# A change to a kernel

A Trainium2 kernel in raw Bass for eight cores. Each change is traced through the code before it is run; then its result is given, and at the end why.

## The inputs

From the reference program:

~~~python
D_MODEL = 1024
BATCH = 4
SEQ = 4096
DEPTH = 1
PLE_DIM = 256
HEAD_DIM = 64
DILATED_CFG = ((128, 1), (512, 4), (2048, 16))
N_GROUPS = 3
HEADS_PER_GROUP = 8
ATT_HEADS = N_GROUPS * HEADS_PER_GROUP
ATT_QKV = ATT_HEADS * HEAD_DIM
ATT_OUT = HEADS_PER_GROUP * HEAD_DIM
ROT_DIM = HEAD_DIM // 4
ROPE_THETA = 500000.0
GLA_HEADS = 4
GLA_DK = 128
GLA_DV = 256
GLA_KEY = GLA_HEADS * GLA_DK
GLA_VAL = GLA_HEADS * GLA_DV
GLA_GATE_RANK = 16
GLA_TAU = 16.0
GLA_CHUNK = 64
EPS = 1e-6
IN_SPLITS = (ATT_QKV, ATT_QKV, ATT_QKV, ATT_OUT,
             GLA_KEY, GLA_KEY, GLA_VAL, GLA_GATE_RANK, GLA_VAL,
             D_MODEL, D_MODEL)
IN_COLS = sum(IN_SPLITS)
def setup_inputs(seed: int = 0) -> dict:
    key = jax.random.key(seed)
    ks = jax.random.split(key, 18)
    f32 = jnp.float32
    def nrm(k, shape, fan_in):
        return jax.random.normal(k, shape, f32) * (fan_in ** -0.5)
    def gain(k, shape):
        return 1.0 + 0.1 * jax.random.normal(k, shape, f32)
    return {
        "x": jax.random.normal(ks[0], (BATCH, SEQ, D_MODEL), f32),
        "p": jax.random.normal(ks[1], (DEPTH, BATCH, SEQ, PLE_DIM), f32),
        "positions": jnp.broadcast_to(jnp.arange(SEQ, dtype=jnp.int32), (BATCH, SEQ)),
        "norm_g": gain(ks[2], (DEPTH, D_MODEL)),
        "w_in": nrm(ks[3], (DEPTH, D_MODEL, IN_COLS), D_MODEL),
        "qk_norm_q": gain(ks[4], (DEPTH, HEAD_DIM)),
        "qk_norm_k": gain(ks[5], (DEPTH, HEAD_DIM)),
        "gla_gate_w2": nrm(ks[6], (DEPTH, GLA_GATE_RANK, GLA_KEY), GLA_GATE_RANK),
        "gla_gate_b": 0.1 * jax.random.normal(ks[7], (DEPTH, GLA_KEY), f32),
        "gla_norm_g": gain(ks[8], (DEPTH, GLA_DV)),
        "w_att_proj": nrm(ks[9], (DEPTH, ATT_OUT, D_MODEL), ATT_OUT),
        "w_gla_proj": nrm(ks[10], (DEPTH, GLA_VAL, D_MODEL), GLA_VAL),
        "w_out": nrm(ks[11], (DEPTH, D_MODEL, D_MODEL), D_MODEL),
        "ple_norm_g": gain(ks[12], (DEPTH, D_MODEL)),
        "w_ple_gate": nrm(ks[13], (DEPTH, D_MODEL, D_MODEL), D_MODEL),
        "w_ple": nrm(ks[14], (DEPTH, PLE_DIM, D_MODEL), PLE_DIM),
    }
~~~

## The kernel

This version passes the check below. Parts that the changes do not touch are left out, as marked.

~~~python
import numpy as np
import ml_dtypes
import concourse.bass as bass
import concourse.mybir as mybir
from concourse.bass_utils import run_bass_kernel_spmd
F32 = mybir.dt.float32
BF16 = mybir.dt.bfloat16
I32 = mybir.dt.int32
AF = mybir.ActivationFunctionType
ALU = mybir.AluOpType
AX = mybir.AxisListType
NPBF = ml_dtypes.bfloat16
D = 1024
T = 2048
NT = T // 128
EPS = 1e-6
C_QA, C_KA, C_VA, C_ZA, C_QG, C_KG, C_VG, C_GLR, C_ZG, C_GA, C_GB = (
# ... lines 18 to 37 left out
        self.d, self.gidx, self.r, self.B, self.halo = d, gidx, r, B, halo
        self.n = n
        self.m = m
        self.L0 = r + d * 128 * B
        self.J = B - 16 // d
        self.kt, self.vt, self.qt = tile, tile + 1, tile + 2
        self.prev_halo = False
def _schedule():
    blocks, NB = _blocks()
    groups, n, m, tile = [], 0, 0, 0
    for gidx, (d, gi) in enumerate(GROUPS):
        lst = []
        for (r, B, halo, bid) in blocks[d]:
# ... lines 51 to 59 left out
GRP, NB = _schedule()
ALLB = [b for g in GRP for b in g]
NTILE = ALLB[-1].qt + 1
OWN_THROUGH = [sum(1 for b in ALLB[:i + 1] if not b.halo) for i in range(NB)]
FREED_BY = {}
for _b in ALLB:
    FREED_BY[_b.kt] = ("k_free", _b.n + 1)
    FREED_BY[_b.vt] = ("v_free", _b.n + 1)
    if not _b.halo:
        FREED_BY[_b.qt] = ("q_free", _b.m + 1)
# ... lines 70 to 78 left out
def group_columns(g):
    if g < 2:
        gi = GROUPS[g + 1][1]
# ... lines 82 to 87 stand in the diff
        self.count = 0
        self.dram(nc)
        self.sbuf()
        self.banks = [nc.alloc_psum_tensor("bank%d" % i, [128, 512], F32).ap() for i in range(8)]
        self.bankb = [b.bitcast(BF16) for b in self.banks]
# ... lines 93 to 95 left out
        self.xs = din("xs", [4096, D], F32)
# ... lines 97 to 99 left out
        self.cbf_d = din("cbf", [128, 13 * 128], BF16)
        self.trif_d = din("trif", [128, 128], F32)
        self.ng_d = din("ng", [128, D], F32)
        self.png_d = din("png", [128, D], F32)
        self.gq_d = din("gqb", [128, 64], F32)
        self.gk_d = din("gkb", [128, 64], F32)
        self.gqk_d = din("gqk", [128, 2], F32)
        self.gn_d = din("gnb", [128, 256], F32)
        self.w2_d = din("w2aug", [32, 512], F32)
# ... lines 109 to 118 left out
    def alloc(self, name, shape, dt):
        nbytes = int(np.prod(shape[1:])) * (4 if dt in (F32, I32) else 2)
        off = (self.top + 63) // 64 * 64
        self.top = off + nbytes
        assert self.top <= 229344, ("SBUF overflow", self.top)
        self.count += 1
        return self.nc.alloc_sbuf_tensor_at("%s_%d" % (name, self.count), list(shape), dt, offset=off).ap()
    def ring(self, name, n, shape, dt):
        return [self.alloc(name, shape, dt) for _ in range(n)]
    def sbuf(self):
        self.top = 16512
        self.cbf = self.alloc("cbf", [128, 13 * 128], BF16)
# ... lines 131 to 135 left out
        self.trif = self.alloc("trif", [128, 128], F32)
        self.gqb = self.alloc("gqb", [128, 64], F32)
        self.gkb = self.alloc("gkb", [128, 64], F32)
        self.gnb = self.alloc("gnb", [128, 256], F32)
        self.w2aug = self.alloc("w2aug", [32, 512], F32)
        self.gqk = self.alloc("gqk", [128, 2], F32)
        self.gprod = self.alloc("gprod", [128, 1], F32)
        end = self.top
        self.top = dead
        self.pTb = [self.alloc("pTb", [128, T], BF16)]
        assert self.top <= end
        self.top = end
# ... lines 148 to 152 left out
        self.wbuf = self.ring("wbuf", 2, [128, 8, 1536], BF16)
# ... lines 154 to 162 left out
        self.top = base
# ... lines 164 to 179 left out
    def sbuf_gla(self, tables, base):
# ... lines 181 to 184 left out
        self.ktT = [second[:, 8192 + k * 512:8192 + (k + 1) * 512] for k in range(8)]
        self.Wvg = self.uaT.rearrange("p c t -> p (c t)").rearrange("p (c n) -> p c n", c=8)
        self.top = tables
        self.xg = [first[:, k * 1024:(k + 1) * 1024] for k in range(12)] + self.ring("xg", 4, [128, D], BF16)
        self.xt = self.ring("xt", 2, [128, D], F32)
        assert self.top <= base
        self.top = base
        self.ef = self.ring("ef", 2, [128, 512], F32)
# ... lines 193 to 195 left out
        self.ktk4 = self.ring("ktk", 2, [128, 4, 4, 128], BF16)
        self.Wgl = self.alloc("Wgl", [128, 8, 16], BF16)
# ... lines 198 to 204 stand in the diff
        am = self.alloc("am", [128, 2, 512], BF16)
        ubst = self.alloc("ubst", [128, 2, 8, 128], BF16)
# ... lines 207 to 213 stand in the diff
        self.vg = [vg[:, k] for k in range(2)]
# ... lines 215 to 221 stand in the diff
        self.kd4 = [x.rearrange("p (i f) -> p i f", f=512) for x in flats]
        self.kd = [[k[:, i] for i in range(4)] for k in self.kd4]
        self.xt += [ubst.rearrange("p a c t -> p (a c t)").bitcast(F32), self.U.rearrange("p h e -> p (h e)")]
        self.top = self.xbase + 24576
# ... lines 226 to 229 left out
        self.angr = self.ring("angr", 2, [128, NB, 8], F32)
        self.kf = self.alloc("kf", [128, NB, 8], F32)
        self.sinT = self.alloc("sinT", [128, NB, 8], F32)
# ... lines 233 to 240 stand in the diff
    def sbuf_merge(self, base, limit):
        self.Wzg = self.wbuf[1][:, :, 0:1024]
        self.Wza = self.wbuf[1][:, :, 1024:1536]
        self.ubT = self.hTh.rearrange("p c t -> p (c t)").rearrange("p (j c t) -> p j c t", c=8, t=128)
        self.top = base
# ... lines 246 to 251 stand in the diff
        self.top = limit
        self.yT = self.alloc("yT", [128, 8, T], BF16)
# ... lines 254 to 259 left out
    def sbuf_final(self, base, limit):
        first = self.hTo.rearrange("p c t -> p (c t)").bitcast(F32)
        second = self.hTh.rearrange("p c t -> p (c t)").bitcast(F32)
        self.x1 = [(first if J < 8 else second)[:, (J % 8) * 1024:(J % 8 + 1) * 1024] for J in range(NT)]
        third = self.uaT.rearrange("p c t -> p (c t)")
        self.top = base
# ... lines 266 to 284 stand in the diff
    "gtab", "rot", "tr", "kT", "qT", "scores", "ex", "pv", "pvA_out", "pvB_out", "rl", "uab", "ua_tr", "ua", "gprod",
# ... lines 286 to 294 left out
def sp_program(nc, m, s):
# ... lines 296 to 325 stand in the diff
    sp.dma_start(out=m.invt, in_=m.invf).then_inc(s["pos_in"], 16)
def sp_attention(nc, m, s):
    sp = nc.sync
    last = GRP[2][0]
    for i, a, b, c, e in iterations():
# ... lines 331 to 347 left out
        if c is not None and c.d != 1:
            sp.wait_ge(s["pvA_out"], c.m + 1)
            sp.wait_ge(s["pvB_out"], c.m + 1)
            row0 = (512 * c.J + c.r) if c.d == 4 else c.r
            sp.dma_start(out=m.scr[c.d][row0:row0 + 127 * c.d + 1:c.d, :],
                         in_=m.ost[c.m % 3].rearrange("p b e -> p (b e)")).then_inc(s["st_out%d" % (c.m % 3)], 16)
# ... lines 354 to 361 stand in the diff
            sp.wait_ge(s["x1"], 2 * (J - 2))
        sp.dma_start(out=m.xt5[J % 3], in_=m.xs[T + J * 128:T + (J + 1) * 128, :]).then_inc(s["xr_in%d" % (J % 3)], 16)
def pe_program(nc, m, s):
# ... lines 365 to 367 left out
    pe_merge(nc, m, s)
# ... lines 369 to 389 stand in the diff
            pe.wait_ge(s["kT"], b.n)
        if b.m >= 1:
            pe.wait_ge(s["qT"], b.m)
        if b.d == 1 and b.J >= 3:
            pe.wait_ge(s["ua"], b.J - 2)
        pe.wait_ge(s["rot"], b.n + 1)
        for w in range(1 if b.halo else 2):
            flat = m.kqn[b.n % 3][:, w].rearrange("p h e -> p (h e)")
            for c in range(4):
                t = pe.transpose(out=pvw[:, w, c, :], in_=flat[:, c * 128:(c + 1) * 128], identity=m.ident)
        t.then_inc(s["tr"], 1)
# ... lines 401 to 435 left out
        J = b.J
# ... lines 437 to 447 left out
        bank = m.banks[6 + st]
# ... lines 449 to 461 left out
    def gla_last():
        pe.wait_ge(s["ubb"], 64)
        pe.wait_ge(s["vg"], 32)
        pe.wait_ge(s["U"], 60)
        uv = m.bankb[3].rearrange("p (c t) -> p c t", t=128)
        for c in range(8):
            t = pe.transpose(out=uv[:, c, :], in_=m.ubb[1][:, c * 128:(c + 1) * 128], identity=m.ident)
        t.then_inc(s["ub_ps"], 1)
    for i, a, b, c, e in iterations():
        if i == 2:
            pe.wait_ge(s["ubT"], 16)
        if i == 3:
            pe.wait_ge(s["v_one"], 7)
            pe.wait_ge(s["am"], 16)
        if i in GROUP_START[1:3]:
            pe.wait_ge(s["w2_in%d" % (GROUP_START.index(i) - 1)], 96)
        if c is not None:
# ... lines 479 to 486 stand in the diff
            if c.d == 1:
                others(c, 0)
# ... lines 489 to 505 stand in the diff
                pe.wait_ge(s["k_free"], NB)
                pe.wait_ge(s["v_free"], NB)
                pe.wait_ge(s["q_free"], 48)
            z_product(nc, m, s, i - NB)
def unit_tokens(m, u):
    src, b = (m.hTh, 3 - u // 4) if u < 16 else (m.hTo, (u - 16) // 4)
    return [src[:, c, b * 512:(b + 1) * 512] for c in range(8)]
def unit_tile(u):
# ... lines 514 to 525 stand in the diff
    def gate_rows(g, bank):
        if g >= 6:
            pe.wait_ge(s["ktT"], 4 * g)
        hT_wait(pe, s, min(4 * g + 4, 32))
        hs = unit_tokens(m, 4 * g)
        for c in range(8):
            mm = pe.matmul(bank[0:16, :], lhsT=m.Wgl[:, c, :], rhs=hs[c], start=(c == 0), stop=(c == 7))
# ... lines 533 to 540 left out
        pe.matmul(m.banks[0], lhsT=m.w2aug[:, h * 128:(h + 1) * 128], rhs=m.glr, start=True, stop=True).then_inc(
            s["lgt_ps"], 1)
    def k_proj(u):
        h = u % 4
        bank = m.banks[(1, 3)[u % 2] if u < 16 else 1]
        if u >= 17:
            pe.wait_ge(s["ktT"], u)
        elif u >= 2:
            pe.wait_ge(s["ktT"], u - 1)
        if u >= 20 and u % 4 == 0:
            pe.wait_ge(s["glr"], u // 4 + 1)
        if u == 0:
            pe.wait_ge(s["wk_in"], 64)
        hs = unit_tokens(m, u)
        for c in range(8):
            mm = pe.matmul(bank, lhsT=m.Wkg[:, c, h * 128:(h + 1) * 128], rhs=hs[c], start=(c == 0), stop=(c == 7))
        mm.then_inc(s["k_ps"], 1)
    def q_proj(u):
        h = u % 4
        bank = m.banks[3 if u < 20 else 0]
# ... lines 561 to 568 left out
        for c in range(8):
            mm = pe.matmul(bank, lhsT=m.Wqg[:, c, h * 128:(h + 1) * 128], rhs=hs[c], start=(c == 0), stop=(c == 7))
        mm.then_inc(s["q_ps"], 1)
    def k_transposes(u):
        bank = (2, 5)[u % 2] if u < 16 else 2
        tv = m.bankb[bank][:, 0:512].rearrange("p (i t) -> p i t", t=128)
        pe.wait_ge(s["ktT"], u + 1)
        if u >= 17:
# ... lines 577 to 582 stand in the diff
        t.then_inc(s["kt_ps"], 1)
# ... lines 584 to 589 stand in the diff
            it, i = 3 - k // 4, k % 4
            mm = pe.matmul(m.banks[6 + c % 2], lhsT=m.xg[k][:, c * 128:(c + 1) * 128], rhs=m.kd[it][i],
                           start=(k == 0), stop=(k == 15))
        mm.then_inc(s["gt_ps"], 1)
    def halo_state(c):
# ... lines 595 to 597 left out
        for h in range(4):
            mm = pe.matmul(m.banks[4 + h // 2][:, (h % 2) * 256:(h % 2 + 1) * 256], lhsT=m.GT[c % 2][:, h * 128:(h + 1) * 128],
# ... lines 600 to 636 left out
    def outputs(j):
# ... lines 638 to 640 left out
        for hp in range(2):
# ... lines 642 to 645 left out
            for hh in range(2):
# ... lines 647 to 653 left out
                mm = pe.matmul(reg, lhsT=m.am[j % 2][:, h, :], rhs=m.vg[j % 2][:, h * 256:(h + 1) * 256],
                               start=False, stop=True)
            mm.then_inc(s["o_ps"], 1)
# ... lines 657 to 685 stand in the diff
        if x >= 1:
            logits(u)
        if x == 0:
# ... lines 689 to 698 stand in the diff
            k_transposes(u - 1)
    halo_state(7)
    k_transposes(19)
    for j in range(16):
# ... lines 703 to 711 left out
        if j < 12:
            logits(u)
# ... lines 714 to 719 stand in the diff
        if j >= 1:
            out_transposes(j - 1)
Z_TILES = [(tg, which, fc) for tg in range(4) for which, n in (("g", 8), ("a", 4)) for fc in range(n)]
def z_product(nc, m, s, k):
    pe = nc.tensor
    tg, which, fc = Z_TILES[k]
    W = m.Wzg if which == "g" else m.Wza
    if k >= 8:
        pe.wait_ge(s["sz"], k - 7)
    for c in range(8):
        mm = pe.matmul(m.banks[k % 8], lhsT=W[:, c, fc * 128:(fc + 1) * 128],
                       rhs=m.hTo[:, c, tg * 512:(tg + 1) * 512], start=(c == 0), stop=(c == 7))
    mm.then_inc(s["z_ps"], 1)
def pe_z(nc, m, s):
# ... lines 734 to 737 left out
    for k in range(3, 48):
# ... lines 739 to 747 stand in the diff
            pe.wait_ge(s["m_in%d" % (fc % 3)], 64 * (fc // 3 + 1))
        B = [m.banks[(4 * it + k) % 8] for k in range(4)]
# ... lines 750 to 766 left out
def pe_final(nc, m, s):
# ... lines 768 to 770 left out
    def out_proj(J):
        for half in range(2):
            if J >= 2:
                pe.wait_ge(s["x1"], 2 * (J - 2) + half + 1)
            for c in range(8):
                mm = pe.matmul(m.banks[2 * (J % 2) + half], lhsT=m.yT[:, c, J * 128:(J + 1) * 128],
                               rhs=m.Wo[:, c, half * 512:(half + 1) * 512], start=(c == 0), stop=(c == 7))
            mm.then_inc(s["o_mm"], 1)
    def transposes(J):
        pe.wait_ge(s["xm"], J + 1)
        if J >= 2:
            pe.wait_ge(s["xnT"], J - 1)
        tv = m.bankb[4 + J % 2].rearrange("p (c t) -> p c t", t=128)
        for c in range(8):
            t = pe.transpose(out=tv[:, c, :], in_=m.xn5[J % 2][:, c * 128:(c + 1) * 128], identity=m.ident)
        t.then_inc(s["f_tr"], 1)
    def ple(J):
        for half in range(2):
            if J >= 2:
                pe.wait_ge(s["sg5m"], 2 * (J - 2) + half + 1)
            for c in range(2):
                mm = pe.matmul(m.banks[4 * (J % 2) + half], lhsT=m.pTb[c][:, J * 128:(J + 1) * 128],
                               rhs=m.Wpl[:, c, half * 512:(half + 1) * 512], start=(c == 0), stop=(c == 1))
            mm.then_inc(s["ple_mm"], 1)
    def gate(J):
        pe.wait_ge(s["xnT"], J + 1)
        for half in range(2):
            if J >= 2:
                pe.wait_ge(s["sg5"], 2 * (J - 2) + half + 1)
            for c in range(8):
# ... lines 801 to 814 stand in the diff
    act_gla(nc, m, s)
    act_attention(nc, m, s)
    act_z(nc, m, s)
# ... lines 818 to 827 stand in the diff
            act.wait_ge(s[TILE_DONE[k - 2][0]], TILE_DONE[k - 2][1])
        act.activation(out=m.rs[k % 2], in_=m.ssq[k % 2], func=AF.Ln, bias=EPS).then_inc(s["lnv"], 1)
# ... lines 830 to 837 stand in the diff
        if c is not None:
# ... lines 839 to 845 stand in the diff
                act.wait_ge(s["ssq"], a.n + a.m - 1)
            act.activation(out=m.sqs[(a.n + a.m) % 2], in_=m.banks[a.kt % 3], func=AF.Square, scale=0.125).then_inc(
# ... lines 848 to 867 left out
def act_exp(nc, m, s, c, st):
    act = nc.scalar
    act.wait_ge(s["scores"], 2 * c.m + st + 1)
    for which in range(2):
        e = 4 * c.m + 2 * st + which
        if e >= 4:
            act.wait_ge(s["pv"], e - 3)
# ... lines 875 to 887 stand in the diff
        act.activation(out=col, in_=col, func=AF.Exp, scale=-0.5).then_inc(s["x_rs"], 1)
    def sines():
        for k, dst in enumerate((m.sinT, m.cosT)):
# ... lines 891 to 896 left out
    def gate(u):
        ef = m.ef[u % 2]
        act.wait_ge(s["lgt_ps"], u + 1)
        if u >= 2:
            act.wait_ge(s["ek"], u - 1)
        if u >= 18:
            act.wait_ge(s["qtT"], u - 17)
            act.wait_ge(s["dec"], u - 17)
        act.activation(out=ef, in_=m.banks[0], func=AF.Exp, scale=-1.0).then_inc(s["ef"], 1)
        act.wait_ge(s["ef"], u + 1)
        act.activation(out=ef, in_=ef, func=AF.Ln, bias=1.0).then_inc(s["sp"], 1)
    def decays(u):
        ef, h = m.ef[u % 2], u % 4
# ... lines 910 to 922 left out
        act.wait_ge(s["dec"], u - 15)
        act.activation(out=ef, in_=ef, func=AF.Exp, scale=-1.0 / 16).then_inc(s["eq"], 1)
    def halo_rows(c):
# ... lines 926 to 933 stand in the diff
            act.wait_ge(s["v_ps"], 2 * j + half + 1)
            if j >= 2:
                act.wait_ge(s["kv_ps"], 2 * (j - 1))
# ... lines 937 to 967 left out
    for u in range(16):
        gate(u + 1)
# ... lines 970 to 976 stand in the diff
        if x >= 1:
            gate(u)
# ... lines 979 to 984 stand in the diff
        act.activation(out=m.Sb[1][:, half * 512:(half + 1) * 512], in_=m.banks[4 + half], func=AF.Copy).then_inc(s["sb0"], 1)
    for j in range(16):
# ... lines 987 to 990 left out
        if j < 12:
            gate(u)
# ... lines 993 to 998 stand in the diff
def act_z(nc, m, s):
    act = nc.scalar
    act.wait_ge(s["rot"], NB)
# ... lines 1002 to 1010 left out
    for it in range(32):
# ... lines 1012 to 1016 left out
def act_final(nc, m, s):
# ... lines 1018 to 1020 left out
    def stats(J):
        col = m.ss5[:, J:J + 1]
        act.wait_ge(s["x1"], 2 * J + 2)
        if J >= 1:
            act.wait_ge(s["f_sq"], J)
# ... lines 1026 to 1046 stand in the diff
    dve_z(nc, m, s)
# ... lines 1048 to 1074 left out
def dve_tables(nc, m, s):
    v = nc.vector
    v.tensor_tensor(out=m.gprod, in0=m.gqk[:, 0:1], in1=m.gqk[:, 1:2], op=ALU.mult).then_inc(s["gprod"], 1)
    v.wait_ge(s["table"], 2)
    for w, gain in enumerate((m.gkb, m.gqb)):
        for half in range(2):
            here = slice(8 * half, 8 * half + 8)
            there = slice(8 - 8 * half, 16 - 8 * half)
            v.tensor_tensor(out=m.cosg[:, :, w, here], in0=m.cosT, in1=gain[:, here].unsqueeze(1).to_broadcast([128, NB, 8]),
                            op=ALU.mult)
            x = v.scalar_tensor_tensor(out=m.sing[:, :, w, here], in0=m.sinT, scalar=-1.0 if half == 0 else 1.0,
# ... lines 1086 to 1096 stand in the diff
        v.tensor_copy(out=m.ubst[1], in_=m.bankb[3].rearrange("p (c t) -> p c t", t=128)).then_inc(s["ubT"], 1)
# ... lines 1098 to 1105 left out
        bank = m.banks[tile % 3].rearrange("p (h e) -> p h e", e=64)
# ... lines 1107 to 1134 left out
    def merged(c, st):
        J = c.J
# ... lines 1137 to 1140 left out
        v.reciprocal(out=m.rl[st], in_=b4[:, :, 64]).then_inc(s["rl"], 1)
        v.wait_ge(s["rl"], 2 * J + st + 1)
        if J >= 2:
# ... lines 1144 to 1153 stand in the diff
            pvw = m.bankb[3].rearrange("p (w c t) -> p w c t", w=2, t=128)
# ... lines 1155 to 1179 left out
        if a is not None:
# ... lines 1181 to 1187 stand in the diff
        if c is not None and c.d == 1:
            merged(c, 1)
def dve_gla(nc, m, s):
# ... lines 1191 to 1194 left out
    v.wait_ge(s["g_zero"], 3)
# ... lines 1196 to 1208 stand in the diff
        if u < 16:
            v.tensor_tensor_scan(out=ef, data0=ef, data1=ef, initial=0.0, op0=ALU.add, op1=ALU.max).then_inc(s["cum"], 1)
# ... lines 1211 to 1217 left out
    def keys(u):
        bank = m.banks[(1, 3)[u % 2] if u < 16 else 1]
# ... lines 1220 to 1225 left out
        v.tensor_tensor(out=m.ktT[unit_tile(u)], in0=bank, in1=m.ek[u % 2], op=ALU.mult).then_inc(s["ktT"], 1)
    def queries(u):
        bank = m.banks[3 if u < 20 else 0]
        v.wait_ge(s["q_ps"], u - 15)
# ... lines 1230 to 1235 stand in the diff
    def key_rows(u):
        bank = (2, 5)[u % 2] if u < 16 else 2
        h = u % 4
        tv = m.bankb[bank][:, 0:512].rearrange("p (i t) -> p i t", t=128)
        v.wait_ge(s["kt_ps"], u + 1)
        if u < 16:
            dst = m.kd4[u // 4][:, :, h * 128:(h + 1) * 128]
        else:
            dst = m.ktk4[(u // 4) % 2][:, :, h, :]
        if u >= 24:
            v.wait_ge(s["kv_ps"], 2 * (4 * ((u - 24) // 4) + 4))
        v.tensor_copy(out=dst, in_=tv).then_inc(s["ktk"], 1)
# ... lines 1248 to 1260 left out
                v.tensor_tensor(out=m.U[:, h, :], in0=m.U[:, h, :], in1=kv, op=ALU.add).then_inc(s["U"], 1)
# ... lines 1262 to 1267 left out
    def out_norm(j):
# ... lines 1269 to 1271 left out
        for h in range(4):
            v.scalar_tensor_tensor(out=m.ubb[j % 2][:, h * 256:(h + 1) * 256],
                                   in0=m.banks[6 + h // 2][:, (h % 2) * 256:(h % 2 + 1) * 256],
                                   scalar=m.ss3[:, h:h + 1], in1=m.gnb, op0=ALU.mult, op1=ALU.mult).then_inc(s["ubb"], 1)
    def out_rows(j):
# ... lines 1277 to 1285 stand in the diff
    normalise(3)
    rows(1)
# ... lines 1288 to 1293 left out
    for u in range(16):
        sums(u + 1)
# ... lines 1296 to 1306 stand in the diff
            sums(u)
# ... lines 1308 to 1324 stand in the diff
            out_rows(j - 2)
# ... lines 1326 to 1330 left out
        if j < 12:
            sums(u)
# ... lines 1333 to 1340 stand in the diff
        if j == 13:
# ... lines 1342 to 1350 left out
    for k, (tg, which, fc) in enumerate(Z_TILES):
# ... lines 1352 to 1358 left out
            v.tensor_tensor(out=dst, in0=dst, in1=m.sz[k % 2], op=ALU.mult).then_inc(s["z_out"], 1)
def dve_merge(nc, m, s):
# ... lines 1361 to 1363 left out
    for it in range(32):
        fc, tg = it // 4, it % 4
        B = [m.banks[(4 * it + k) % 8] for k in range(4)]
# ... lines 1367 to 1374 left out
        v.tensor_tensor(out=m.yT[:, fc, tg * 512:(tg + 1) * 512], in0=m.y1[it % 2], in1=m.sg[1], op=ALU.add).then_inc(
            s["yT"], 1)
def dve_final(nc, m, s):
    v = nc.vector
# ... lines 1379 to 1384 stand in the diff
            v.wait_ge(s["o_mm"], 2 * J + half + 1)
# ... lines 1386 to 1400 stand in the diff
# ... lines 1401 to 1403 left out
            v.tensor_tensor(out=sg, in0=m.banks[4 * (J % 2) + half], in1=sg, op=ALU.mult).then_inc(s["sg5m"], 1)
# ... lines 1405 to 1413 left out
def columns(m, c0, c1, col, width):
    return m.w_in[c0 * 128:c1 * 128, col:col + width].rearrange("(c p) n -> p c n", p=128)
# ... lines 1416 to 1421 stand in the diff
        pool.wait_ge(s["k_ps"], 2 * k + 1)
        pool.dma_start(out=m.Wqg[:, 4 * k:4 * k + 4, :], in_=columns(m, 4 * k, 4 * k + 4, C_QG, 512)).then_inc(s["wq_in"], 16)
    for k in range(4):
        pool.wait_ge(s["k_ps"], 2 * k + 5)
        c, col = 4 * (k % 2), 512 * (k // 2)
        pool.dma_start(out=m.Wvg[:, c:c + 4, col:col + 512], in_=columns(m, c, c + 4, C_VG + col, 512)).then_inc(s["wv_in"], 16)
    pool.wait_ge(s["gt_ps"], 8)
    for j in range(16):
        if j < 6:
            pool.wait_ge(s["v_ps"], 2 * j + 2)
            o, col = ((512, C_KA + 1024), (1024, C_VA + 1024), (0, C_QA + 1024))[j // 2]
# ... lines 1433 to 1463 left out
    for fc in range(8):
        if fc >= 3:
            pool.wait_ge(s["y_ps"], 8 * (fc - 2))
        for (nch, off), src in zip(FC_PART, srcs):
# ... lines 1468 to 1486 left out
    for J in range(NT):
# ... lines 1488 to 1509 left out
    cbf = np.concatenate([ident, m_prev, m_cur, m_halo, tri, m_prev, m_cur, m_prev, m_cur,
                          m_halo, m_cur, m_halo, m_cur], axis=1).astype(NPBF)
# ... lines 1512 to 1517 left out
    blocks, NB = _blocks()
# ... lines 1519 to 1521 left out
    w2aug = np.zeros((32, 512), np.float32)
    w2aug[0:16] = gla_gate_w2[0]
    w2aug[16] = gla_gate_b[0]
# ... lines 1525 to 1538 left out
    for core in range(8):
        b, hf = core // 2, core % 2
        cbf, tri = _host_consts(hf)
        xs = np.zeros((4096, D), np.float32)
# ... lines 1543 to 1566 left out
    for core in range(8):
# ... lines 1568 to 1570 left out
~~~

## The check

Each version is built for the chip and then run in the instruction-level simulator with its race detector on. The run must end, and the outputs must be finite and agree with the reference within bounds. A version can fail by a data race, a semaphore race, a deadlock, NaN or inf, wrong values, a read of memory that it has not written, or a refusal by the build. The simulator fills memory that was never written with NaN and refuses most reads of bytes that still belong to an earlier tile.

## Change 1, to the kernel above

~~~diff
--- before.py
+++ after.py
@@ -82,6 +82,14 @@
         return ((0, C_QA + gi * 512), (512, C_KA + gi * 512), (1024, C_VA + gi * 512))
     return ((0, C_ZG), (512, C_ZG + 512), (1024, C_ZA))
 X_ORDER = [j for b in (3, 2, 1, 0) for j in range(4 * b, 4 * b + 4)] + list(range(16, 32))
+X_STEPS = ([[0, 1, 2, 3]] + [[4, 5], [6, 7]] + [[t] for t in range(8, 22)] + [[22, 23], [24, 25], [26, 27], []]
+           + [[28], [29], [30], [31], []])
+def x_slot(t):
+    return t % 4 if t < 28 else t % 2
+X_BEFORE = [max([p for p in range(t) if x_slot(p) == x_slot(t)], default=None) for t in range(32)]
+X_USES = [sum(1 for p in range(t) if x_slot(p) == x_slot(t)) for t in range(32)]
+def x_bank(t):
+    return 6 + t % 2 if t < 22 else 2
 class Memory:
     def __init__(self, nc):
         self.nc = nc
@@ -198,7 +206,7 @@
         self.ngb = self.alloc("ngb", [128, D], F32)
         qt = self.alloc("qtT", [128, 8, 4, 128], BF16)
         self.qtT = [qt[:, k] for k in range(8)]
-        self.xn = [qt[:, 2 * k:2 * k + 2].rearrange("p a i t -> p (a i t)") for k in range(4)]
+        self.xn = [qt[:, 2 * k:2 * k + 2].rearrange("p a i t -> p (a i t)") for k in (2, 3)]
         late = self.alloc("late", [128, 2, 1024], BF16)
         self.U = self.alloc("U", [128, 4, 256], F32)
         vg = self.alloc("vg", [128, 2, 1024], BF16)
@@ -207,7 +215,7 @@
         ubb = self.alloc("ubb", [128, 2, 1024], BF16)
         self.junk3 = self.alloc("junk", [128, 256], BF16)
         self.dec = self.alloc("dec", [128, 4, 16], F32)
-        self.ss1 = self.dec.rearrange("p h j -> p (h j)")[:, 0:32]
+        self.ss1 = self.alloc("ssx", [128, 32], F32)
         self.nr = self.ring("nr", 5, [128, 4], F32)
         self.ss3 = self.alloc("ss", [128, 4], F32)
         self.Sb = [late[:, k] for k in range(2)]
@@ -215,7 +223,6 @@
         self.ubb = [ubb[:, k] for k in range(2)]
         self.GT = [am[:, k] for k in range(2)]
         self.am = [g.rearrange("p (h t) -> p h t", t=128) for g in self.GT]
-        self.junk = am.rearrange("p a n -> p (a n)")
         self.ubst = [ubst[:, k] for k in range(2)]
         self.ktk = [self.ktk4[k // 4][:, k % 4] for k in range(8)]
         flats = [x.rearrange("p a b -> p (a b)") for x in (late, ubb, vg)] + [self.ktk4[1].rearrange("p i h t -> p (i h t)")]
@@ -233,8 +240,9 @@
         self.cosT = self.alloc("cosT", [128, NB, 8], F32)
         assert self.top <= self.xbase + 24576 + 16384
     def xn_of(self, t):
-        j = X_ORDER[t]
-        return self.xg[j] if j < 16 else self.xn[t % 4]
+        if t < 16:
+            return self.xg[X_ORDER[t]]
+        return self.xn[t % 2] if t < 28 else self.xg[12 + t % 4]
     def hT_of(self, t):
         j = X_ORDER[t]
         return (self.hTh if j < 16 else self.hTo)[:, :, (j % 16) * 128:(j % 16 + 1) * 128]
@@ -246,6 +254,7 @@
         self.wfc = self.ring("wfc", 3, [128, 28, 128], BF16)
         self.sg = self.ring("sg", 2, [128, 512], F32)
         self.y1 = self.ring("yb", 2, [128, 512], F32)
+        self.merge_top = self.top
         assert self.top <= limit
         self.top = limit
         self.sz = self.ring("sz", 2, [128, 512], F32)
@@ -266,19 +275,21 @@
         fourth = self.alloc("xnT", [128, 8192], BF16)
         self.xnT = [(third if J < 8 else fourth)[:, (J % 8) * 1024:(J % 8 + 1) * 1024].rearrange("p (c t) -> p c t", t=128)
                     for J in range(NT)]
-        self.xt5 = self.ring("xr", 3, [128, D], F32)
         self.o5 = self.ring("of", 2, [128, D], F32)
         self.xn5 = self.ring("xm", 2, [128, D], BF16)
+        assert self.top <= self.merge_top
+        self.top = self.merge_top
+        self.xt5 = self.ring("xr", 3, [128, D], F32)
+        self.pngb = self.alloc("pngb", [128, D], F32)
         self.junk5 = self.alloc("junk", [128, D], BF16)
         self.ss5 = self.alloc("ss", [128, NT], F32)
-        self.pngb = self.alloc("pngb", [128, D], F32)
         self.sg5 = self.xt5[0:2]
         assert self.top <= limit, (self.top, limit)
     def hsrc(self, L0, n, step, c):
         src, s = (self.hTh, L0) if L0 < T else (self.hTo, L0 - T)
         return src[:, c, s:s + (n - 1) * step + 1:step]
 SIGNALS = (
-    "const_a", "const_b", "pos_in", "x_in0", "x_in1", "x_in2", "x_in3", "wgl_in", "wk_in", "wq_in", "wv_in", "w1_in", "w2_in0", "w2_in1", "w2_in2",
+    "cbf_in", "ngb_in", "w2_in", "const_b", "pos_in", "x_in0", "x_in1", "x_in2", "x_in3", "wgl_in", "wk_in", "wq_in", "wv_in", "w1_in", "w2_in0", "w2_in1", "w2_in2",
     "x_sq", "x_ln", "x_rs", "xn", "x_tr", "hT",
     "posf", "ang", "angstep", "angle", "table",
     "v_one", "k_mm", "v_mm", "q_mm", "k_free", "v_free", "q_free", "sqk", "sqq", "ssq", "lnv", "rs", "rt1", "rt2",
@@ -296,30 +307,26 @@
     sp_gla(nc, m, s)
     sp_attention(nc, m, s)
     sp_final(nc, m, s)
-def unit_tiles(u):
-    return range(4 + 2 * u, min(6 + 2 * u, 32))
 def sp_gla(nc, m, s):
     sp = nc.sync
     def x_load(t):
         j = X_ORDER[t]
-        if t >= 4:
-            sp.wait_ge(s["xn"], t - 3)
-        sp.dma_start(out=m.xt[t % 4], in_=m.xs[j * 128:(j + 1) * 128, :]).then_inc(s["x_in%d" % (t % 4)], 16)
+        if X_BEFORE[t] is not None:
+            sp.wait_ge(s["xn"], X_BEFORE[t] + 1)
+        sp.dma_start(out=m.xt[x_slot(t)], in_=m.xs[j * 128:(j + 1) * 128, :]).then_inc(s["x_in%d" % x_slot(t)], 16)
     x_load(0)
-    sp.dma_start(out=m.cbf, in_=m.cbf_d).then_inc(s["const_a"], 16)
-    sp.dma_start(out=m.ngb, in_=m.ng_d).then_inc(s["const_a"], 16)
     x_load(1)
+    sp.dma_start(out=m.cbf, in_=m.cbf_d).then_inc(s["cbf_in"], 16)
+    sp.dma_start(out=m.ngb, in_=m.ng_d).then_inc(s["ngb_in"], 16)
     x_load(2)
     x_load(3)
-    sp.dma_start(out=m.w2aug, in_=m.w2_d).then_inc(s["const_b"], 16)
-    x_load(4)
-    x_load(5)
-    for dst, src in ((m.trif, m.trif_d), (m.gqb, m.gq_d), (m.gkb, m.gk_d), (m.gqk, m.gqk_d),
-                     (m.gnb, m.gn_d)):
+    sp.dma_start(out=m.w2aug, in_=m.w2_d).then_inc(s["w2_in"], 16)
+    for t in range(4, 8):
+        x_load(t)
+    for dst, src in ((m.trif, m.trif_d), (m.gqb, m.gq_d), (m.gkb, m.gk_d), (m.gqk, m.gqk_d), (m.gnb, m.gn_d)):
         sp.dma_start(out=dst, in_=src).then_inc(s["const_b"], 16)
-    for u in range(13):
-        for t in unit_tiles(u + 1):
-            x_load(t)
+    for t in range(8, 32):
+        x_load(t)
     sp.wait_ge(s["k_ps"], 32)
     sp.wait_ge(s["q_ps"], 16)
     sp.dma_start(out=m.posi, in_=m.posb).then_inc(s["pos_in"], 16)
@@ -354,8 +361,7 @@
 FC_PART = ((4, 0), (8, 4), (8, 12), (8, 20))
 def sp_final(nc, m, s):
     sp = nc.sync
-    sp.wait_ge(s["yT"], 32)
-    sp.wait_ge(s["y_ps"], 64)
+    sp.wait_ge(s["z_ps"], 48)
     sp.dma_start(out=m.pngb, in_=m.png_d).then_inc(s["png_in"], 16)
     for J in range(NT):
         if J >= 3:
@@ -369,21 +375,17 @@
     pe_final(nc, m, s)
 def hT_wait(eng, s, n):
     eng.wait_ge(s["hT"], n)
+def attn_project(nc, m, s, b, tile, col, done):
+    pe = nc.tensor
+    W = m.wbuf[b.gidx % 2][:, :, col:col + 512]
+    if tile >= 3:
+        who, count = FREED_BY[tile - 3]
+        pe.wait_ge(s[who], count)
+    for c in range(8):
+        mm = pe.matmul(m.banks[tile % 3], lhsT=m.hsrc(b.L0, 128, b.d, c), rhs=W[:, c, :], start=(c == 0), stop=(c == 7))
+    mm.then_inc(s[done], 1)
 def pe_attention(nc, m, s):
     pe = nc.tensor
-    pe.wait_ge(s["w1_in"], 96)
-    pe.wait_ge(s["qtT"], 16)
-    pe.wait_ge(s["ef"], 32)
-    pe.wait_ge(s["ktT"], 32)
-    pe.wait_ge(s["ubT"], 15)
-    def project(b, tile, col, done):
-        W = m.wbuf[b.gidx % 2][:, :, col:col + 512]
-        if tile >= 3:
-            who, count = FREED_BY[tile - 3]
-            pe.wait_ge(s[who], count)
-        for c in range(8):
-            mm = pe.matmul(m.banks[tile % 3], lhsT=m.hsrc(b.L0, 128, b.d, c), rhs=W[:, c, :], start=(c == 0), stop=(c == 7))
-        mm.then_inc(s[done], 1)
     def transposes(b):
         pvw = m.bankb[3].rearrange("p (w c t) -> p w c t", w=2, t=128)
         if b.n >= 1:
@@ -479,8 +481,8 @@
             scores(c, 0)
         if b is not None:
             transposes(b)
-        if a is not None:
-            project(a, a.kt, 512, "k_mm")
+        if a is not None and i >= 2:
+            attn_project(nc, m, s, a, a.kt, 512, "k_mm")
         if e is not None:
             out_transposes(e)
         if c is not None:
@@ -489,17 +491,17 @@
             pv(c, 0, 0)
             pv(c, 0, 1)
             scores(c, 1)
-        if a is not None:
-            project(a, a.vt, 1024, "v_mm")
-        if i == 0:
-            gla_last()
+        if a is not None and i >= 1:
+            attn_project(nc, m, s, a, a.vt, 1024, "v_mm")
         if c is not None:
             if c.d == 1:
                 others(c, 1)
             pv(c, 1, 0)
             pv(c, 1, 1)
         if a is not None and not a.halo:
-            project(a, a.qt, 0, "q_mm")
+            attn_project(nc, m, s, a, a.qt, 0, "q_mm")
+        if i == 1:
+            gla_last()
         if NB <= i < NB + 3:
             if i == NB:
                 pe.wait_ge(s["w2_in2"], 96)
@@ -514,12 +516,14 @@
     return (u // 4) % 2 * 4 + u % 4
 def pe_gla(nc, m, s):
     pe = nc.tensor
-    pe.wait_ge(s["const_a"], 32)
+    pe.wait_ge(s["cbf_in"], 16)
     def x_transposes(t):
         pe.wait_ge(s["xn"], t + 1)
-        if t >= 2:
+        if t >= 22:
+            pe.wait_ge(s["hT"], t)
+        elif t >= 2:
             pe.wait_ge(s["hT"], t - 1)
-        pv = m.bankb[6 + t % 2].rearrange("p (c t) -> p c t", t=128)
+        pv = m.bankb[x_bank(t)].rearrange("p (c t) -> p c t", t=128)
         for c in range(8):
             x = pe.transpose(out=pv[:, c, :], in_=m.xn_of(t)[:, c * 128:(c + 1) * 128], identity=m.ident)
         x.then_inc(s["x_tr"], 1)
@@ -577,6 +581,8 @@
             pe.wait_ge(s["ktk"], u)
         elif u >= 2:
             pe.wait_ge(s["ktk"], u - 1)
+        if 16 <= u < 20:
+            pe.wait_ge(s["hT"], min(24 + 2 * (u - 16), 28))
         src = m.ktT[unit_tile(u)]
         for i in range(4):
             t = pe.transpose(out=tv[:, i, :], in_=src[:, i * 128:(i + 1) * 128], identity=m.ident)
@@ -584,6 +590,7 @@
     def halo_rows(c):
         if c == 0:
             pe.wait_ge(s["ktk"], 16)
+            pe.wait_ge(s["hT"], 22)
         if c >= 2:
             pe.wait_ge(s["gt"], c - 1)
         for k in range(16):
@@ -657,29 +664,35 @@
     def out_transposes(j):
         pe.wait_ge(s["ubb"], 4 * j + 4)
         pe.wait_ge(s["ktk"], min(20 + j + 1, 32))
-        if j >= 1:
+        if j < 3:
+            pe.wait_ge(s["hT"], 30 + j)
+        if j == 14:
+            pe.wait_ge(s["vg"], 32)
+            pe.wait_ge(s["U"], 60)
+        elif j >= 1:
             pe.wait_ge(s["ubT"], j)
-        uv = m.bankb[2].rearrange("p (c t) -> p c t", t=128)
+        uv = m.bankb[4 if j == 14 else 2].rearrange("p (c t) -> p c t", t=128)
         for c in range(8):
             t = pe.transpose(out=uv[:, c, :], in_=m.ubb[j % 2][:, c * 128:(c + 1) * 128], identity=m.ident)
         t.then_inc(s["ub_ps"], 1)
-    for t in range(4):
+    for t in X_STEPS[0]:
         x_transposes(t)
     pe.wait_ge(s["wgl_in"], 16)
     gate_rows(0, m.banks[4])
     pe.wait_ge(s["g_zero"], 3)
-    pe.wait_ge(s["const_b"], 96)
+    pe.wait_ge(s["w2_in"], 16)
     logits(0)
+    k_proj(0)
     for u in range(16):
         logits(u + 1)
         if u % 4 == 2:
             if u >= 6:
                 pe.wait_ge(s["glr"], u // 4 + 1)
             gate_rows(u // 4 + 1, m.banks[4])
-        k_proj(u)
         if u >= 1:
+            k_proj(u)
             k_transposes(u - 1)
-        for t in unit_tiles(u):
+        for t in X_STEPS[1 + u]:
             x_transposes(t)
     for x in range(4):
         u = 16 + x
@@ -689,10 +702,15 @@
             k_proj(u)
             k_transposes(15)
         halo_rows(2 * x)
+        if X_STEPS[17 + x]:
+            pe.wait_ge(s["ktk"], 16 + max(0, x - 1))
+            x_transposes(X_STEPS[17 + x][0])
         if x >= 1:
             k_proj(u)
             halo_state(2 * x - 1)
         halo_rows(2 * x + 1)
+        if X_STEPS[17 + x]:
+            x_transposes(X_STEPS[17 + x][1])
         q_proj(u)
         halo_state(2 * x)
         if x >= 1:
@@ -714,6 +732,20 @@
             k_proj(u)
         if j < 15:
             state_sum(j)
+        for t in X_STEPS[21 + j] if j < 4 else ():
+            pe.wait_ge(s["ktk"], 20 + j)
+            x_transposes(t)
+        if j == 13:
+            pe.wait_ge(s["w1_in"], 96)
+            pe.wait_ge(s["qtT"], 16)
+            pe.wait_ge(s["ef"], 32)
+            attn_project(nc, m, s, ALLB[0], ALLB[0].kt, 512, "k_mm")
+        if j == 14:
+            pe.wait_ge(s["ktT"], 32)
+            attn_project(nc, m, s, ALLB[0], ALLB[0].vt, 1024, "v_mm")
+        if j == 15:
+            pe.wait_ge(s["ubT"], 14)
+            attn_project(nc, m, s, ALLB[1], ALLB[1].kt, 512, "k_mm")
         outputs(j)
         if j < 12:
             q_proj(u)
@@ -739,9 +771,11 @@
         z_product(nc, m, s, k)
 def pe_merge(nc, m, s):
     pe = nc.tensor
-    pe.wait_ge(s["z_out"], 48)
     for it in range(32):
         fc, tg = it // 4, it % 4
+        if fc == 0:
+            pe.wait_ge(s["z_out"], 12 * (tg + 1))
+            pe.wait_ge(s["sz"], 44 if it == 0 else 48)
         tok = slice(tg * 512, (tg + 1) * 512)
         wt = m.wfc[fc % 3]
         if tg == 0:
@@ -801,14 +835,18 @@
                 mm = pe.matmul(m.banks[4 * (J % 2) + 2 + half], lhsT=m.xnT[J][:, c, :],
                                rhs=m.Wpg[:, c, half * 512:(half + 1) * 512], start=(c == 0), stop=(c == 7))
             mm.then_inc(s["pg_mm"], 1)
-    for J in range(NT + 2):
-        if J < NT:
-            out_proj(J)
+    for J in range(NT):
+        out_proj(J)
         if J >= 2:
             transposes(J - 2)
+    pe.wait_ge(s["x1"], 30)
+    ple(0)
+    transposes(14)
     pe.wait_ge(s["x1"], 32)
+    gate(0)
+    transposes(15)
     pe.wait_ge(s["xnT"], 16)
-    for J in range(NT):
+    for J in range(1, NT):
         ple(J)
         gate(J)
 def act_program(nc, m, s):
@@ -818,10 +856,9 @@
     act_merge(nc, m, s)
     act_final(nc, m, s)
 def act_attention(nc, m, s):
+    act_turns(nc, m, s, 1, NB + 4)
+def act_turns(nc, m, s, lo, hi):
     act = nc.scalar
-    act.wait_ge(s["kv_ps"], 30)
-    act.wait_ge(s["qtT"], 16)
-    own_before = None
     def inverse_root(k):
         act.wait_ge(s["ssq"], k + 1)
         if k >= 2:
@@ -830,8 +867,13 @@
         act.wait_ge(s["lnv"], k + 1)
         act.activation(out=m.rs[k % 2], in_=m.rs[k % 2], func=AF.Exp, scale=-0.5).then_inc(s["rs"], 1)
     for i, a, b, c, e in iterations():
-        if i == 1:
+        if not lo <= i < hi:
+            continue
+        if i == 0:
+            act.wait_ge(s["kv_ps"], 30)
+            act.wait_ge(s["qtT"], 16)
             act.wait_ge(s["gtab"], 1)
+        own_before = ALLB[i - 1] if 1 <= i <= NB and not ALLB[i - 1].halo else None
         if i == 3:
             act.wait_ge(s["ubT"], 16)
             act.wait_ge(s["u_st1"], 128)
@@ -839,7 +881,6 @@
             act_exp(nc, m, s, c, 0)
         if own_before is not None:
             inverse_root(own_before.n + own_before.m + 1)
-        own_before = a if a is not None and not a.halo else None
         if a is not None:
             act.wait_ge(s["k_mm"], a.n + 1)
             if a.n + a.m >= 2:
@@ -875,13 +916,14 @@
         act.activation(out=m.PT[e % 4], in_=m.banks[4 + which], func=AF.Exp, scale=0.125).then_inc(s["ex"], 1)
 def act_gla(nc, m, s):
     act = nc.scalar
-    act.wait_ge(s["const_a"], 32)
     def stats(t):
         col = m.ss1[:, t:t + 1]
-        act.wait_ge(s["x_in%d" % (t % 4)], 16 * (t // 4 + 1))
-        if t >= 1:
-            act.wait_ge(s["x_sq"], t)
-        act.activation(out=m.junk, in_=m.xt[t % 4], func=AF.Square, accum_out=col).then_inc(s["x_sq"], 1)
+        act.wait_ge(s["x_in%d" % x_slot(t)], 16 * (X_USES[t] + 1))
+        if 18 <= t < 28:
+            act.wait_ge(s["x_tr"], t - 1)
+        elif t >= 28:
+            act.wait_ge(s["gt_ps"], 8)
+        act.activation(out=m.xn_of(t), in_=m.xt[x_slot(t)], func=AF.Square, accum_out=col).then_inc(s["x_sq"], 1)
         act.wait_ge(s["x_sq"], t + 1)
         act.activation(out=col, in_=col, func=AF.Ln, scale=1.0 / D, bias=EPS).then_inc(s["x_ln"], 1)
         act.wait_ge(s["x_ln"], t + 1)
@@ -926,8 +968,6 @@
         act.wait_ge(s["gt_ps"], c + 1)
         if c >= 2:
             act.wait_ge(s["s_ps"], c - 1)
-        else:
-            act.wait_ge(s["x_sq"], 32)
         act.activation(out=m.GT[c % 2], in_=m.banks[6 + c % 2], func=AF.Copy).then_inc(s["gt"], 1)
     def values(j):
         for half in range(2):
@@ -970,7 +1010,7 @@
         if u % 4 == 2:
             gate_rows(u // 4 + 1, m.banks[4])
         decays(u)
-        for t in unit_tiles(u + 1):
+        for t in X_STEPS[2 + u]:
             stats(t)
     for x in range(4):
         u = 16 + x
@@ -979,6 +1019,8 @@
         decays(u)
         halo_rows(2 * x)
         halo_rows(2 * x + 1)
+        for t in X_STEPS[18 + x]:
+            stats(t)
     for half in range(2):
         act.wait_ge(s["s_ps"], 8)
         act.wait_ge(s["u0"], half + 1)
@@ -993,6 +1035,10 @@
             decays(u)
         if j < 15:
             states(j)
+        for t in X_STEPS[22 + j] if j < 4 else ():
+            stats(t)
+        if j == 15:
+            act_turns(nc, m, s, 0, 1)
         norms(j)
         if j == 13:
             sines()
@@ -1026,21 +1072,27 @@
         act.activation(out=m.junk5, in_=m.x1[J], func=AF.Square, accum_out=col).then_inc(s["f_sq"], 1)
         act.wait_ge(s["f_sq"], J + 1)
         act.activation(out=col, in_=col, func=AF.Sqrt, scale=1.0 / D, bias=EPS).then_inc(s["f_root"], 1)
-    for J in range(NT + 2):
-        if J < NT:
-            stats(J)
-        if J >= 2:
-            act.wait_ge(s["f_tr"], J - 1)
-            tv = m.bankb[4 + J % 2].rearrange("p (c t) -> p c t", t=128)
-            act.activation(out=m.xnT[J - 2], in_=tv, func=AF.Copy).then_inc(s["xnT"], 1)
-    act.wait_ge(s["x1"], 32)
-    for J in range(NT):
+    def transposed(J):
+        act.wait_ge(s["f_tr"], J + 1)
+        tv = m.bankb[4 + J % 2].rearrange("p (c t) -> p c t", t=128)
+        act.activation(out=m.xnT[J], in_=tv, func=AF.Copy).then_inc(s["xnT"], 1)
+    def gate(J):
         for half in range(2):
             hc = slice(half * 512, (half + 1) * 512)
             act.wait_ge(s["pg_mm"], 2 * J + half + 1)
             if J >= 2:
                 act.wait_ge(s["of"], 2 * (J - 2) + half + 1)
             act.activation(out=m.sg5[J % 2][:, hc], in_=m.banks[4 * (J % 2) + 2 + half], func=AF.Sigmoid).then_inc(s["sg5"], 1)
+    for J in range(NT):
+        stats(J)
+        if J >= 2:
+            transposed(J - 2)
+    transposed(14)
+    act.wait_ge(s["x1"], 32)
+    gate(0)
+    transposed(15)
+    for J in range(1, NT):
+        gate(J)
 def dve_program(nc, m, s):
     dve_gla(nc, m, s)
     dve_attention(nc, m, s)
@@ -1086,11 +1138,9 @@
                                        in1=gain[:, there].unsqueeze(1).to_broadcast([128, NB, 8]), op0=ALU.mult, op1=ALU.mult)
     x.then_inc(s["gtab"], 1)
 def dve_attention(nc, m, s):
+    dve_turns(nc, m, s, 1, NB + 4)
+def dve_turns(nc, m, s, lo, hi):
     v = nc.vector
-    v.wait_ge(s["gtab"], 1)
-    v.wait_ge(s["gprod"], 1)
-    v.wait_ge(s["kv_ps"], 30)
-    v.wait_ge(s["eq"], 16)
     def gla_last():
         v.wait_ge(s["ub_ps"], 16)
         v.wait_ge(s["u_st1"], 112)
@@ -1144,10 +1194,15 @@
             v.wait_ge(s["ua_tr"], J - 1)
         v.tensor_tensor(out=m.uab[J % 2][:, 4 * st:4 * st + 4, :], in0=b4[:, :, 0:64],
                         in1=m.rl[st].to_broadcast([128, 4, 64]), op=ALU.mult).then_inc(s["uab"], 1)
-    own_before = None
     for i, a, b, c, e in iterations():
-        p = own_before
-        own_before = a if a is not None and not a.halo else None
+        if not lo <= i < hi:
+            continue
+        if i == 0:
+            v.wait_ge(s["gtab"], 1)
+            v.wait_ge(s["gprod"], 1)
+            v.wait_ge(s["kv_ps"], 30)
+            v.wait_ge(s["eq"], 16)
+        p = ALLB[i - 1] if 1 <= i <= NB and not ALLB[i - 1].halo else None
         if p is not None:
             sums(p.n + p.m + 1, "sqq", p.m + 1)
         if b is not None:
@@ -1181,7 +1236,7 @@
             norm_tile(a.n + a.m, a.kt, a.n, 0, "k_free")
             if a.halo:
                 rotary(a)
-        if i == 0:
+        if i == 1:
             gla_last()
         if i == 2:
             v.wait_ge(s["u_st1"], 128)
@@ -1196,13 +1251,11 @@
     v.memset(m.rmask[:, 0:512:128], 0.0).then_inc(s["g_zero"], 1)
     def normalise(t):
         v.wait_ge(s["x_rs"], t + 1)
-        if t >= 20:
-            v.wait_ge(s["x_tr"], t - 3)
-        v.scalar_tensor_tensor(out=m.xn_of(t), in0=m.xt[t % 4], scalar=m.ss1[:, t:t + 1], in1=m.ngb, op0=ALU.mult,
+        v.scalar_tensor_tensor(out=m.xn_of(t), in0=m.xt[x_slot(t)], scalar=m.ss1[:, t:t + 1], in1=m.ngb, op0=ALU.mult,
                                op1=ALU.mult).then_inc(s["xn"], 1)
     def rows(t):
         v.wait_ge(s["x_tr"], t + 1)
-        v.tensor_copy(out=m.hT_of(t), in_=m.bankb[6 + t % 2].rearrange("p (c t) -> p c t", t=128)).then_inc(s["hT"], 1)
+        v.tensor_copy(out=m.hT_of(t), in_=m.bankb[x_bank(t)].rearrange("p (c t) -> p c t", t=128)).then_inc(s["hT"], 1)
     def sums(u):
         ef, h = m.ef[u % 2], u % 4
         v.wait_ge(s["sp"], u + 1)
@@ -1230,6 +1283,8 @@
         v.wait_ge(s["eq"], u - 15)
         if u >= 24:
             v.wait_ge(s["o_ps"], 2 * (4 * ((u - 24) // 4) + 4))
+        if u == 20:
+            v.wait_ge(s["x_tr"], 28)
         v.scalar_tensor_tensor(out=m.qtT[unit_tile(u)], in0=bank.rearrange("p (i t) -> p i t", t=128), scalar=128.0 ** -0.5,
                                in1=m.ef[u % 2].rearrange("p (i t) -> p i t", t=128), op0=ALU.mult, op1=ALU.mult).then_inc(
             s["qtT"], 1)
@@ -1277,9 +1332,9 @@
         v.wait_ge(s["ub_ps"], j + 1)
         if j >= 2:
             v.wait_ge(s["u_st%d" % (j % 2)], 16 * (j // 2))
-        uv = m.bankb[2].rearrange("p (c t) -> p c t", t=128)
+        uv = m.bankb[4 if j == 14 else 2].rearrange("p (c t) -> p c t", t=128)
         v.tensor_copy(out=m.ubst[j % 2], in_=uv).then_inc(s["ubT"], 1)
-    v.wait_ge(s["const_a"], 32)
+    v.wait_ge(s["ngb_in"], 16)
     for t in range(3):
         normalise(t)
     rows(0)
@@ -1296,11 +1351,10 @@
         keys(u)
         if u >= 1:
             key_rows(u - 1)
-        for t in unit_tiles(u):
+        for t in X_STEPS[1 + u]:
             rows(t)
-        for t in unit_tiles(u + 1):
+        for t in X_STEPS[2 + u]:
             normalise(t)
-    v.wait_ge(s["x_tr"], 32)
     for x in range(4):
         u = 16 + x
         if x >= 1:
@@ -1308,17 +1362,23 @@
         if x == 0:
             keys(u)
             key_rows(15)
-        else:
+        for t in X_STEPS[17 + x][:1]:
+            rows(t)
+        if x >= 1:
             keys(u)
+        for t in X_STEPS[17 + x][1:]:
+            rows(t)
         queries(u)
         if x >= 1:
             key_rows(u - 1)
+        for t in X_STEPS[18 + x]:
+            normalise(t)
     key_rows(19)
     for half in range(2):
         v.wait_ge(s["s_ps"], 8)
         v.tensor_copy(out=m.U[:, 2 * half:2 * half + 2, :], in_=m.banks[4 + half].rearrange("p (h e) -> p h e", e=256)).then_inc(
             s["u0"], 1)
-    v.wait_ge(s["const_b"], 96)
+    v.wait_ge(s["const_b"], 80)
     for j in range(16):
         u = 20 + j
         if j >= 2:
@@ -1333,8 +1393,14 @@
             keys(u)
         if j < 15:
             states(j)
+        for t in X_STEPS[21 + j] if j < 4 else ():
+            rows(t)
         if j < 12:
             queries(u)
+        for t in X_STEPS[22 + j] if j < 4 else ():
+            normalise(t)
+        if j == 15:
+            dve_turns(nc, m, s, 0, 1)
         if j == 12:
             dve_positions(nc, m, s)
             dve_angles(nc, m, s, 0)
@@ -1379,6 +1445,15 @@
     v.wait_ge(s["y_ps"], 64)
     v.wait_ge(s["yT"], 32)
     v.wait_ge(s["png_in"], 16)
+    def normed(J):
+        col = m.ss5[:, J:J + 1]
+        v.wait_ge(s["f_root"], J + 1)
+        v.reciprocal(out=col, in_=col).then_inc(s["f_rec"], 1)
+        v.wait_ge(s["f_rec"], J + 1)
+        if J >= 2:
+            v.wait_ge(s["f_tr"], J - 1)
+        v.scalar_tensor_tensor(out=m.xn5[J % 2], in0=m.x1[J], scalar=col, in1=m.pngb, op0=ALU.mult, op1=ALU.mult).then_inc(
+            s["xm"], 1)
     for J in range(NT):
         for half in range(2):
             hc = slice(half * 512, (half + 1) * 512)
@@ -1386,15 +1461,10 @@
             v.wait_ge(s["xr_in%d" % (J % 3)], 16 * (J // 3 + 1))
             v.tensor_tensor(out=m.x1[J][:, hc], in0=m.banks[2 * (J % 2) + half], in1=m.xt5[J % 3][:, hc],
                             op=ALU.add).then_inc(s["x1"], 1)
-        col = m.ss5[:, J:J + 1]
-        v.wait_ge(s["x1"], 2 * J + 2)
-        v.wait_ge(s["f_root"], J + 1)
-        v.reciprocal(out=col, in_=col).then_inc(s["f_rec"], 1)
-        v.wait_ge(s["f_rec"], J + 1)
-        if J >= 2:
-            v.wait_ge(s["f_tr"], J - 1)
-        v.scalar_tensor_tensor(out=m.xn5[J % 2], in0=m.x1[J], scalar=col, in1=m.pngb, op0=ALU.mult, op1=ALU.mult).then_inc(
-            s["xm"], 1)
+        if J >= 1:
+            normed(J - 1)
+    v.wait_ge(s["x1"], 32)
+    normed(15)
     for J in range(NT):
         for half in range(2):
             hc = slice(half * 512, (half + 1) * 512)
@@ -1416,6 +1486,7 @@
 def pool_gla(nc, m, s):
     pool = nc.gpsimd
     pool.dma_start(out=m.Wgl, in_=columns(m, 0, 8, C_GLR, 16)).then_inc(s["wgl_in"], 16)
+    pool.wait_ge(s["x_in1"], 16)
     for k in range(4):
         pool.dma_start(out=m.Wkg[:, 2 * k:2 * k + 2, :], in_=columns(m, 2 * k, 2 * k + 2, C_KG, 512)).then_inc(s["wk_in"], 16)
     for k in range(2):
~~~

### Trace

1. Hunks in order.
- X_STEPS, x_slot, X_BEFORE, X_USES, x_bank: new order for the 32 token tiles; x_bank is 6/7 for t<22, bank 2 after.
- sbuf_gla: xn is two buffers (qtT slots 4–7); ss1 gets its own 128 bytes; junk goes; xn_of(t≥28) is xg[12..15].
- sbuf_merge/sbuf_final: merge_top; xr, pngb, junk, ss sit after it.
- SIGNALS: cbf_in, ngb_in and w2_in replace const_a.
- sp_gla, sp_final: load order; sp_final waits z_ps 48.
- PE: attn_project hoisted, first projections at j=13..15; bank 2 waits in k_transposes and out_transposes; x_transposes threaded through the x and j loops.
- pe_merge waits by tg; pe_final, act_final and dve_final reordered.
- ACT/DVE: act_turns, dve_turns; Square now writes xn_of(t); rows/normalise follow X_STEPS.
- Pool: waits x_in1 16.

2. Indices. X_STEPS[0]=[0..3], [1]=[4,5], [2]=[6,7], [3..16]=8..21, [17]=[22,23], [18]=[24,25], [19]=[26,27], [20]=[], [21..24]=28..31, [25]=[]. PE transposes [1+u], then [17+x], then [21+j]; DVE `rows` uses the same indices, and normalise and ACT stats run one ahead. Every tile is covered once: at u=15 DVE normalises [17]=[22,23], at x=0 [24,25], at x=1 [26,27], at x=3 [28].

3. Input slots. t=28: slot 0, X_BEFORE 24, so SP waits xn 25; X_USES 7, so stats waits x_in0 128. t=30: slot 0, X_BEFORE 28, X_USES 8, 144. One load is in flight per semaphore, so the counts add up. Slots 2 and 3 (ubst, U) end with t=26 and 27, normalised at x=1, ahead of the U copy and out_rows on the same engine.

4. Does Square into xn_of hit live data? For t=18..27 `act.wait_ge(s["x_tr"], t - 1)` means transposes(t-2), the last reader of that buffer, completed. For t≥28 the xg rows are read by halo_rows, and `gt_ps` 8 covers all eight. normalise waits x_rs, which follows Square. qtT slot 4 is first written at u=20, behind `v.wait_ge(s["x_tr"], 28)`. These close.

5. Constants. cbf_in 16 and w2_in 16 guard PE; ngb_in 16 guards DVE; const_b now has five DMAs, 80, matching the new wait. ACT's stats reads no constant, so losing const_a is harmless there. A const_b wait in the left-out lines cannot be judged.

6. hT counts for projections. gate_rows(1) at u=2 needs 8: tiles 0..7 were transposed by the end of u=1. g=2 at u=6 needs 12, g=4 at u=14 needs 20 (X_STEPS[14]=[19], done at u=13). No cycle appears.

7. Banks 6/7. halo_rows(0) waits hT 22, i.e. rows(20) and rows(21) are out of banks 6 and 7 before `m.banks[6 + c % 2]` is written. Good.

8. Bank 2 from t=22. At x=0: `ktk` ≥16, then x_transposes(22) with hT≥22; k_transposes(14)'s bank 2 data was copied by ktk 15. x_transposes(23) waits hT 23, so rows(22) has finished. Fine on entry.

9. Bank 2 leaving: k_transposes(16). Its call is `k_transposes(u - 1)` at the end of the x≥1 body, so u=16 there means x=1, u=17 means x=2, u=18 means x=3. PE at x=1: logits(17), halo_rows(2), x_transposes(24), k_proj(17), halo_state(1), halo_rows(3), x_transposes(25), q_proj(17), halo_state(2), k_transposes(16). The last writes `m.bankb[2][:, 0:512]`, which x_transposes(25) has just filled for rows(25) to read. rows(25) completing is hT 26. The added wait is `min(24 + 2 * (u - 16), 28)` = 24 for u=16. x_transposes(25) already waited hT 25, so the new wait adds nothing.

10. Does another wait cover rows(25)? k_transposes(16) waits ktT 17, which is keys(16), done at x=0, and ktk 15. k_proj(17) waits ktT 17. DVE at x=1 runs sums(17), rows(24), keys(17), rows(25), queries(17), key_rows(16), normalise(26), normalise(27). A wait for hT 26, qtT 2 or ktk 17 would imply rows(25) (queries(17) and key_rows(16) follow it). Nothing printed leads from rows(25) back to PE.

11. Timing. rows(25) stands behind keys(17), which needs k_ps 18 and ACT's decay chain, while PE has only q_proj(17) and halo_state(2) to issue before overwriting. DVE reads bank 2 as PE may write it. The Trainium skill's PSUM page says the engines are not arbitrated and two engines on one bank × quadrant must be semaphore-guarded. Even if the read happened to come first, it is unordered.

12. x=2 repeats it. x_transposes(26) and (27) precede k_transposes(17), whose wait is hT 26 and ktk 17 (key_rows(16), at the end of DVE's x=1). rows(27) is hT 28, so it is not covered. At x=3 the value is 28 and no new tile was transposed, so it closes. The formula is two short for u=16 and 17.

13. The j loop. x_transposes(28) at j=0 waits ktk 20, and out_transposes(0) waits hT 30, then 31 and 32, so rows(29..31) are covered there. This contrasts with step 12.

14. Early attention. kt of ALLB[0] in bank 0 waits qtT 16 and ef 32; vt in bank 1 waits ktT 32; ALLB[1].kt waits ubT 14, with out_transposes(14) moved to bank 4 behind vg 32 and U 60. Those close. gtab is awaited at j=15 on DVE itself; where dve_tables is called is left out.

15. Final memory. fourth+of+xm = 16384+8192+4096 = 28672 bytes; printed merge buffers are 21504+4096+4096 = 29696, so the merge_top assert holds. The limit is not computable from the printed lines.

16. Weighing: the bank 2 overwrite at x=1 is unordered on every schedule, and comes before any late-phase doubt. No printed cycle stops the run sooner. Forecast: the race detector reports PE's k_transposes(16) write against DVE's rows(25) read of bank 2.

Verdict before the run: it fails with a data race (chance of passing: 6 in 100).

### Result

The version failed with a data race.

~~~text
PsumBankConflict: PSUM bank conflict (core 0): DVE READ(bank2) and the earlier PE WRITE(bank2) both use PSUM bank 2, partitions 0-31, and nothing orders them: the earlier instruction is PE instruction #570 and engine DVE is only synchronized with PE instructions through #554.
Prior Instruction I-1167 :  PE Matmult out=[dt.bfloat16@bank2_set+384:[[1024, 128], [1, 128]]] in=[dt.bfloat16@cbf_1_43_set:[[1664, 128], [1, 128]], dt.bfloat16@wbuf_14_56_set+8576:[[12288, 128], [1, 128]]] start_tensor_calc=True stop_tensor_calc=True is_transpose=True tile_size=(128, 128) tile_position=(0, 0)  update:S[s_kt_ps]++1
Current Instruction I-13634 : DVE TensorCopy out=[dt.bfloat16@hTo_10_52_set+1152:[[16384, 128], [2048, 8], [1, 128]]] in=[dt.bfloat16@bank2_set:[[1024, 128], [1, 1024]]]  update:S[s_hT]++1
~~~

## Trying a fix

Step 9: PE #570, `s_kt_ps` at bank2+384, is `k_transposes(16)`; the DVE copy to hTo+1152 is `rows(25)`. DVE knows PE only through #554. Required `hT`: 26, then 28. Likewise `k_transposes(20)`, necessarily after j=0's `k_proj(20)` and `x_transposes(28)`, needs 29.

~~~diff
--- before.py
+++ after.py
@@ -582,6 +582,6 @@
         elif u >= 2:
             pe.wait_ge(s["ktk"], u - 1)
-        if 16 <= u < 20:
-            pe.wait_ge(s["hT"], min(24 + 2 * (u - 16), 28))
+        if 16 <= u <= 20:
+            pe.wait_ge(s["hT"], (26, 28, 28, 28, 29)[u - 16])
         src = m.ktT[unit_tile(u)]
         for i in range(4):
~~~

Each wait now counts the last token tile PE put in bank 2 before the key transposes. The counted copies need only earlier PE work: `rows(25)` precedes `queries(17)` and `key_rows(16)`, and `rows(28)` follows `states(0)`, so no cycle is visible. No memory changes. The risk is a second fault in the early projections, the final phase or left-out lines, hidden by this race. Chance of passing: 77 in 100.

The patched version passed the check.

The run confirms that the raised counts close the reported race and that no other fault stops the check; the patched version was not run on a chip. It cures the fault: each wait reaches the last copy out of bank 2, and the change's new order stays whole. At u = 18 and 19 the 28 adds no order. The try places `k_transposes(20)` by inference, since its call and the waits beside it are left out; the 29 was not tested alone, so its need is not proven.

## Why change 1 failed

The last reader of a bank × quadrant has to be ordered before another producer's next write to it. The Trainium skill's PSUM page says that the hardware does not arbitrate between engines meeting in one bank × quadrant. Before the change the token tiles passed only through banks 6 and 7, so the `ktk` wait was enough for `k_transposes(16)` in bank 2. From tile 22 on, the change puts them in bank 2, and its `hT` wait of 24 before `k_transposes(16)` stops short of the 26 that `rows(25)` reaches.

On a chip the collision could return wrong values, and even a later read would copy overwritten columns.

The trace in hindsight. The forecast was right. Steps 9 and 10 decided it: the first set the wait's count against the count needed, the second looked through the other printed waits for one that would cover it. Step 12 carried the same arithmetic to the next trip.

Step 13 checked rows 29 to 31 but did not ask what guards `rows(28)` before `k_transposes(20)`; the patched version adds a wait there. Step 10 had to leave the left-out waits of `q_proj` and `halo_state` open; the message settles that they gave no order. Steps 5, 14 and 15 also rest in part on left-out lines; the passing run clears them in the simulator only.

To carry over. When another producer is threaded into a shared PSUM bank, compute for each later writer of that bank the count that its last reader reaches, trip by trip; a wait no higher than one already passed on that queue for the same semaphore adds no order, as long as the semaphore is not reset or lowered in between.
